# A change to a kernel

A Trainium2 kernel in raw Bass for eight cores. Each change is traced through the code before it is run; then its result is given, and at the end why.

## The inputs

From the reference program:

~~~python
D_MODEL = 1024
BATCH = 8
SEQ = 2048
DEPTH = 4
D_MIX = D_MODEL
EPS = 1e-6
GLA_HEADS = 4
GLA_DV_TOTAL = D_MIX // 2
GLA_DK_TOTAL = GLA_DV_TOTAL // 2
GLA_DK = GLA_DK_TOTAL // GLA_HEADS
GLA_DV = GLA_DV_TOTAL // GLA_HEADS
GLA_LOW_RANK = 16
GLA_GATE_NORM = 16.0
GLA_CHUNK = 64
S5_WIDTH = D_MIX // 4
S5_GROUP = 16
S5_GROUPS = S5_WIDTH // S5_GROUP
S5_STATE = 64
S5_DT_MIN = 1e-3
S5_DT_MAX = 1e-1
RG_WIDTH = D_MIX // 4
RG_HEADS = 4
RG_HEAD_DIM = RG_WIDTH // RG_HEADS
RG_CONV = 4
RG_C = 8.0
D_FF = 2816
FFN_CONV = 3
IN_SIZES = (GLA_DK_TOTAL, GLA_DK_TOTAL, GLA_DV_TOTAL, GLA_DV_TOTAL, GLA_LOW_RANK, S5_WIDTH, RG_WIDTH, RG_WIDTH)
D_IN = 2 * GLA_DK_TOTAL + 2 * GLA_DV_TOTAL + GLA_LOW_RANK + S5_WIDTH + 2 * RG_WIDTH
def setup_inputs(seed: int = 0) -> dict:
    key = jax.random.key(seed)
    ks = jax.random.split(key, 32)
    f32 = jnp.float32
    L = DEPTH
    G, P = S5_GROUPS, S5_STATE
    def nrm(k, shape, scale):
        return scale * jax.random.normal(k, shape, f32)
    def gain(k, shape):
        return 1.0 + 0.02 * jax.random.normal(k, shape, f32)
    a0 = jax.random.uniform(ks[23], (L, RG_WIDTH), f32, 0.9, 0.999)
    return {
        "x": jax.random.normal(ks[0], (BATCH, SEQ, D_MODEL), f32),
        "attn_norm": gain(ks[1], (L, D_MODEL)),
        "w_in": nrm(ks[2], (L, D_MODEL, D_IN), D_MODEL ** -0.5),
        "gla_w_gk_up": nrm(ks[3], (L, GLA_LOW_RANK, GLA_DK_TOTAL), GLA_LOW_RANK ** -0.5),
        "gla_b_gk": nrm(ks[4], (L, GLA_DK_TOTAL), 0.1),
        "gla_norm": gain(ks[5], (L, GLA_DV)),
        "s5_lambda_re": -0.5 + nrm(ks[6], (L, G, P), 0.01),
        "s5_lambda_im": jnp.pi * jnp.arange(P, dtype=f32) + nrm(ks[7], (L, G, P), 0.01),
        "s5_log_dt": jax.random.uniform(ks[8], (L, G), f32, math.log(S5_DT_MIN), math.log(S5_DT_MAX)),
        "s5_b_re": nrm(ks[9], (L, G, P, S5_GROUP), (2 * S5_GROUP) ** -0.5),
        "s5_b_im": nrm(ks[10], (L, G, P, S5_GROUP), (2 * S5_GROUP) ** -0.5),
        "s5_c_re": nrm(ks[11], (L, G, S5_GROUP, P), (2 * P) ** -0.5),
        "s5_c_im": nrm(ks[12], (L, G, S5_GROUP, P), (2 * P) ** -0.5),
        "s5_d": nrm(ks[13], (L, S5_WIDTH), 1.0),
        "s5_w_glu": nrm(ks[14], (L, S5_WIDTH, S5_WIDTH), S5_WIDTH ** -0.5),
        "s5_b_glu": nrm(ks[15], (L, S5_WIDTH), 0.01),
        "s5_norm": gain(ks[16], (L, S5_WIDTH)),
        "rg_conv_w": nrm(ks[17], (L, RG_CONV, RG_WIDTH), RG_CONV ** -0.5),
        "rg_conv_b": nrm(ks[18], (L, RG_WIDTH), 0.01),
        "rg_w_a": nrm(ks[19], (L, RG_HEADS, RG_HEAD_DIM, RG_HEAD_DIM), RG_HEAD_DIM ** -0.5),
        "rg_b_a": nrm(ks[20], (L, RG_WIDTH), 0.01),
        "rg_w_x": nrm(ks[21], (L, RG_HEADS, RG_HEAD_DIM, RG_HEAD_DIM), RG_HEAD_DIM ** -0.5),
        "rg_b_x": nrm(ks[22], (L, RG_WIDTH), 0.01),
        "rg_lambda": jnp.log(a0) - jnp.log1p(-a0),
        "rg_norm": gain(ks[24], (L, RG_WIDTH)),
        "w_out": nrm(ks[25], (L, D_MIX, D_MODEL), D_MIX ** -0.5),
        "mlp_norm": gain(ks[26], (L, D_MODEL)),
        "w_up": nrm(ks[27], (L, D_MODEL, 2 * D_FF), D_MODEL ** -0.5),
        "mlp_conv_w": nrm(ks[28], (L, FFN_CONV, D_FF), FFN_CONV ** -0.5),
        "mlp_conv_b": nrm(ks[29], (L, D_FF), 0.01),
        "w_down": nrm(ks[30], (L, D_FF, D_MODEL), D_FF ** -0.5),
        "final_norm": gain(ks[31], (D_MODEL,)),
    }
~~~

## The kernel

This version passes the check below. Parts that the changes do not touch are left out, as marked.

~~~python
import contextlib
import math
import numpy as np
import concourse.bass as bass
import concourse.mybir as mybir
from concourse.bass_utils import run_bass_kernel_spmd
F32 = mybir.dt.float32
BF16 = mybir.dt.bfloat16
I32 = mybir.dt.int32
ALU = mybir.AluOpType
AF = mybir.ActivationFunctionType
DEPTH = 4
NT = 2048
TB = 512
NBB = 4
DM = 1024
DFF = 2816
NJ = 22
EPS = 1e-6
PI = math.pi
# ... lines 21 to 28 left out
class Steps:
    def __init__(self, handle, names):
        self.h = handle
        self.place = {n: i for i, n in enumerate(names)}
        assert len(self.place) == len(names)
        self.per = len(names)
        self.n = 0
    def at(self, blk, name):
        return blk * self.per + self.place[name] + 1
    def end(self, blk):
        return (blk + 1) * self.per
    def did(self, ins, blk, name):
        assert self.n + 1 == self.at(blk, name), (self.n, blk, name)
        ins.then_inc(self.h, 1)
        self.n += 1
class Loads:
    def __init__(self, handle):
# ... lines 46 to 51 stand in the diff
    LAST0 = NBLK - NBB
    def dram(name, shape, dt=F32, kind="ExternalInput"):
        return nc.dram_tensor(name, shape, dt, kind=kind).ap()
    x_d = dram("x", [DM, NT])
    out_d = dram("out", [DM, NT], kind="ExternalOutput")
    xs_d = nc.dram_tensor("xs", [DM, NT], F32).ap()
    cc_d = dram("cc", [128, NCC])
    id_d = dram("idm", [128, 128])
    seg_d = dram("seg", [128, TB])
    pl_d = dram("pl", [DEPTH, 128, NPL])
    pz_d = dram("pz", [DEPTH, 128, NPS])
    win_d = dram("w_in", [DEPTH, 14, 128, 8, 128])
    wgl_d = dram("w_gl", [DEPTH, 128, 8, 16])
    wv_d = dram("w_v", [DEPTH, 128, 8, 512])
# ... lines 66 to 71 stand in the diff
    wglu_d = dram("wglu", [DEPTH, 256, 256])
    cur = [16512]
    SB_TOP = 229376
    def alloc(name, shape, dt, at=None):
        size = int(np.prod(shape[1:])) * (4 if dt in (F32, I32) else 2)
        off = ((cur[0] if at is None else at) + 31) // 32 * 32
        assert off + size <= SB_TOP, (name, shape, off, size, off + size - SB_TOP)
        t = nc.alloc_sbuf_tensor_at(name, list(shape), dt, offset=off)
        if at is None:
            cur[0] = off + size
        return t, off + size
    def A_(name, shape, dt):
        return alloc(name, shape, dt)[0]
    xb = [A_("xb%d" % i, [128, 8, TB], F32) for i in range(3)]
    AM = A_("AM", [128, 8, TB], BF16)
    AF_ = A_("AF", [128, 8, TB], BF16)
    interm = A_("interm", [128, NJ, TB], BF16)
    upw = [A_("upw%d" % i, [128, 8, 256], BF16) for i in range(3)]
    wdn0 = cur[0]
    wdn = [A_("wdn%d" % i, [128, NJ, 128], BF16) for i in range(2)]
    wv, wv_end = alloc("wv", [128, 8, 512], BF16, at=wdn0)
    assert wv_end <= cur[0]
    wct = [A_("wct%d" % i, [128, 8, 128], BF16) for i in range(4)]
    qkg0 = cur[0]
    qT = A_("qT", [128, 2, TB], BF16)
    kT = A_("kT", [128, 2, TB], BF16)
    gT = A_("gT", [128, 4, TB], BF16)
# ... lines 99 to 102 left out
    uT = A_("uT", [128, 2, TB], BF16)
# ... lines 104 to 113 left out
    U = A_("U", [128, 2, 2, 128], F32)
# ... lines 115 to 144 left out
    identb = A_("identb", [128, 128], BF16)
    onesb = A_("onesb", [128, 128], BF16)
    segb = A_("segb", [128, TB], BF16)
# ... lines 148 to 150 left out
    wgk = A_("wgk_sb", [128, 256], BF16)
    rgw = A_("rgw", [128, 2, 2, 64], BF16)
    wglu = A_("wglu_sb", [128, 2, 256], BF16)
# ... lines 154 to 165 left out
    def SA(name, shape, dt=F32):
# ... lines 167 to 185 left out
    def sem(name):
        return st.enter_context(nc.semaphore(name))
    K8 = range(8)
    INT = ['u0', 'u1', 'x0', 'x1', 'r0', 'r1', 'q0', 'q1', 'k0', 'k1', 'v0', 'v1', 'v2', 'v3', 'g0', 'g1', 'g2', 'g3', 'gl']
    IN_AT = {0: (0, 1), 1: (2, 3), 3: (4, 5), 4: (6, 7), 5: (8, 9), 6: (10, 11), 7: (12, 13), 8: (14, 15), 9: (16, 17), 10: (18,)}
    IN_ACT = ['u0', 'x0', 'r0', 'r1', 'q0', 'k0', 'v0', 'v2', 'g0', 'g1', 'g2', 'g3', 'gl']
    IN_DVE = ['u1', 'x1', 'q1', 'k1', 'v1', 'v3', 'g0', 'g1', 'g2', 'g3']
    nm_act = Steps(sem("nm_act"), [*K8, 'ln', 'ex'])
    nm_pe = Steps(sem("nm_pe"), ['s'])
    nm_dve = Steps(sem("nm_dve"), list(K8))
    ip_pe = Steps(sem("ip_pe"), INT)
    ip_act = Steps(sem("ip_act"), IN_ACT)
    ip_dve = Steps(sem("ip_dve"), IN_DVE)
    rg_pool = Steps(sem("rg_pool"), ['hist', ('hl', 0), ('hl', 1)])
    rg_act = Steps(sem("rg_act"), [(s, k) for k in range(2) for s in ('xcb', 'tr', 'ti', 'ea', 'e2', 'ln', 'ex')]
                   + [('sq', 0), ('sq', 1), 'nln', 'nex'])
    rg_dve = Steps(sem("rg_dve"), [('c%d' % i, 0) for i in range(4)] + [('min', 0), ('m1', 0)] + [('c%d' % i, 1) for i in range(4)]
                   + [('m2', 0), ('scan', 0), ('mul', 0), ('min', 1), ('m1', 1), ('m2', 1), ('scan', 1), ('mul', 1), ('n', 0), ('n', 1)])
    rg_pe = Steps(sem("rg_pe"), [('gr', 0), ('gi', 0), ('gr', 1), ('gi', 1), 'n'])
    s5_dve = Steps(sem("s5_dve"), ['a0', 'a1', 'a2', 'a3', 'a4', 'a5', *[(s, pr) for pr in K8 for s in 'ri'],
                                   'o0', 'o1', 'o2', 'o3', 'o4', 'o5', ('y', 0), ('y', 1), ('gl', 0), ('gl', 1), ('n', 0), ('n', 1)])
    s5_act = Steps(sem("s5_act"), [('gelu', 0), ('gelu', 1), ('th', 0), ('th', 1), ('sq', 0), ('sq', 1), 'ln', 'ex'])
    s5_pe = Steps(sem("s5_pe"), [*[('h', a) for a in range(4)], ('y', 0), ('y', 1), ('glu', 0), ('glu', 1), 'n'])
    s5_pool = Steps(sem("s5_pool"), ['p0', 'p1', 'p2', 'p3', 'cr', 'ci', 's0', ('c', 0), ('c', 1)])
    ga_act = Steps(sem("ga_act"), ['e0', 'e1', 'l0', 'l1', 'r', 'eq0', 'eq1', 'ek0', 'ek1', 'kt0',
                                   *[x for p in range(2) for x in [('V', p, n) for n in K8] + [('sq', 2 * p), ('sq', 2 * p + 1),
                                     ('ln', 2 * p), ('ln', 2 * p + 1), ('ex', 2 * p), ('ex', 2 * p + 1)]]])
    ga_dve = Steps(sem("ga_dve"), ['sc0', 'sc1', 'gm', 'cy', 'gd', 're', 'D0', 'D1', 'q0', 'q1', 'k0', 'k1', 'kt1',
                                   *[x for p in range(2) for x in [('m', 2 * p), ('m', 2 * p + 1)] + [('U', p, n) for n in K8]
                                     + [('stt', 2 * p), ('stt', 2 * p + 1), ('mul', 2 * p), ('mul', 2 * p + 1)]]])
    ga_pe = Steps(sem("ga_pe"), ['gk0', 'gk1', 'tr0', 'tr1', *[x for p in range(2) for x in
                  [('sc', 2 * p), ('sc', 2 * p + 1), ('kv', p), ('O', 2 * p), ('O', 2 * p + 1), ('ss', 2 * p), ('ss', 2 * p + 1)]]])
    op_pe = Steps(sem("op_pe"), list(K8))
    op_dve = Steps(sem("op_dve"), list(K8))
    ff_pe = Steps(sem("ff_pe"), [(s, j) for j in range(NJ) for s in 'ug'] + [('d', i) for i in K8])
    ff_act = Steps(sem("ff_act"), [x for j in range(NJ) for x in ([('gelu', j - 1)] if j else []) + [('c', j), ('i', j)]] + [('gelu', NJ - 1)])
    ff_dve = Steps(sem("ff_dve"), [x for j in range(NJ) for x in ([('tt', j - 1)] if j else []) + [('s1', j), ('s2', j)]] + [('tt', NJ - 1)])
    ff_pool = Steps(sem("ff_pool"), [x for j in range(NJ) for x in ([('cy', j - 1)] if j else []) + [('h', j)]] + [('cy', NJ - 1)])
    fd_dve = Steps(sem("fd_dve"), list(K8))
    cst_dve = Steps(sem("cst_dve"), ['ones', 'eps0', 'eps1', 'eps2', 'hpi', 'ln8', 'lnh', 'kt', 'e5', 's0'])
    su_dve = Steps(sem("su_dve"), ['g0', 'g1', 'g2', 'g3', 'k1', 'k2', 'nb', 'ha', 'hx', 'hg', 'tA', 'clip9', 'w8', 'ang', 'clipT',
                                   'abs9', 'absT', 'B', 'E5r', 'E5', 'Wr', 'W'])
    su_chain = Steps(sem("su_chain"), [0])
    su_act = Steps(sem("su_act"), ['e', 'l', 'dt', 'eA', 'mag', 'sn9', 'snT', 'cs9', 'csT', *[('KT', a) for a in range(4)],
# ... lines 230 to 241 stand in the diff
    rows_by_s = lambda ap: ap.rearrange("p (c s) -> p s c", s=8)
    PLc = lambda l, c, n=1: pl[l % 2][:, c:c + n]
    G_AN, G_MN, G_FN, G_GN, G_S5, G_RG = 0, 8, 16, 24, 25, 27
    R_K1, R_K2, R_NB, R_HA, R_HX, R_HG = 0, 2, 4, 6, 8, 10
    Gc = lambda l, c: gains[l % 2][:, c:c + 1]
    Rc = lambda l, c: rgc[l % 2][:, c:c + 1]
    WCT = 23
    nwct = lambda m, i: WCT * m + i
    IN_W = {n: i for i, n in enumerate([n for n in INT if n[0] != 'v'])}
    up_slot = lambda s, j: (NJ * s + j) % 3
    up_cnt = lambda s, j: (NJ * s + j) // 3 + 1
    dn_cnt = lambda s, i: s * 4 + i // 2 + 1
    ERS = [Aa, T2]
    lastlayer = lambda s: s >= LAST0
    def xload_cnt(m):
        return m // 3 + 1
    NFQ = 2 * NBLK
    NF_ORDER = [LAST0 + 1, LAST0 + 2, LAST0, LAST0 + 3]
    RELOAD = LAST0
# ... lines 261 to 266 stand in the diff
        def mm(out, lhsT, rhs, start, stop, **kw):
            return e.matmul(out, lhsT=lhsT, rhs=rhs, start=start, stop=stop, **kw)
        def norm_sum(q, src):
            if q == 0:
# ... lines 271 to 273 left out
            for k in K8:
                e.wait_ge(nm_act.h, nm_act.at(q, k))
                ins = mm(ps[:, 4, :], onesb[:], src[:, k, :], k == 0, k == 7)
            nm_pe.did(ins, q, 's')
        def in_free(m, c):
            if c >= 0:
                n = INT[c]
                s = ip_dve if n in IN_DVE else ip_act
                e.wait_ge(s.h, s.at(m, n))
        def in_tile(m, c):
            n = INT[c]
            bank = 4 + c % 2
            if c == 0:
                e.wait_ge(nm_dve.h, nm_dve.end(2 * m))
# ... lines 288 to 291 left out
                    e.wait_ge(su_dve.h, su_dve.end(m // NBB))
            if c == 4:
                e.wait_ge(s5_dve.h, s5_dve.at(m, 'a4'))
            else:
# ... lines 296 to 308 stand in the diff
            ip_pe.did(ins, m, n)
        def rg_gates(m, k):
            if k == 0:
                e.wait_ge(lw_l.h, lw_l.after(6 * (m // NBB + 1)))
# ... lines 313 to 316 left out
            for gi in range(2):
                for hl in range(2):
                    ins = mm(ps[QS(hl), 6 + gi, :], rgw[QS(hl), gi, k, :], xcb[QS(hl), :], True, True)
                rg_pe.did(ins, m, (('gr', 'gi')[gi], k))
        def s5_h(m):
            e.wait_ge(ip_act.h, ip_act.at(m, 'x0'))
            e.wait_ge(ip_dve.h, ip_dve.at(m, 'x1'))
            for k in range(2):
                for ri in range(2):
                    off = k * 128 + ri * 64
                    for s in K8:
# ... lines 328 to 379 left out
        def ga_scores(m, p):
            for hl in range(2):
# ... lines 382 to 385 left out
                else:
                    e.wait_ge(ga_dve.h, ga_dve.at(m, ('stt', hl)))
# ... lines 388 to 391 left out
        def ga_kv(m, p):
# ... lines 393 to 397 left out
            for n in K8:
                hh, b = n % 2, n // 2
                for hl in range(2):
                    h = 2 * p + hl
                    ins = mm(ps[QS(hl), 6 + hh, b * 128:(b + 1) * 128], ktok[QS(hh), b, p, QS(hl)],
                             vtok[QS(hh), b, h * 128:(h + 1) * 128], True, True)
            ga_pe.did(ins, m, ('kv', p))
        def ga_out(m, p):
            for hl in range(2):
                h = 2 * p + hl
                e.wait_ge(ga_dve.h, ga_dve.at(m, ('m', h)))
                for b in range(4):
                    tb = slice(b * 128, (b + 1) * 128)
                    mm(ps[:, 4 + hl, tb], vtok[:, b, h * 128:(h + 1) * 128], PT[:, hl, tb], b == 0, False, skip_group_check=True)
                for n in range(1 if m % NBB == 0 else 0, 8):
                    e.wait_ge(ga_act.h, ga_act.at(m, ('V', p, n)))
                    ins = mm(ps[:, 4 + hl, n * 64:(n + 1) * 64], Vb[QS(hl), n, :], qT[QS(hl), p, n * 64:(n + 1) * 64],
                             False, n == 7, skip_group_check=True)
                ga_pe.did(ins, m, ('O', h))
        def ga_ss(m, p):
            e.wait_ge(ga_dve.h, ga_dve.at(m, ('U', p, 7)))
            for hl in range(2):
                h = 2 * p + hl
                e.wait_ge(ga_act.h, ga_act.at(m, ('sq', h)))
                ins = mm(ps[:, 6 + hl, :], onesb[:], AM[:, h, :], True, True)
# ... lines 423 to 429 stand in the diff
                e.wait_ge(s5_dve.h, s5_dve.end(m))
            if i >= 4:
                e.wait_ge(op_dve.h, op_dve.at(m, i - 4))
            for k in K8:
                ins = mm(ps[:, 4 + i % 4, :], wct[w % 4][:, k, :], AM[:, k, :], k == 0, k == 7)
            op_pe.did(ins, m, i)
        def mix_step(m, j):
            if j == 2:
                s5_h(m)
            for c in IN_AT.get(j, ()):
# ... lines 440 to 482 left out
        def setup_wh(l, n):
            k, ri, s4 = n // 4, n // 2 % 2, n % 2
            bank = 6 + n % 2
            if l == 0 and n == 0:
                e.wait_ge(idb_l.h, idb_l.after(1))
            if n >= 2:
                e.wait_ge(su_act.h, su_act.at(l, ('WH', n - 2)))
            for i in range(4):
                ins = mm(ps[:, bank, i * 128:(i + 1) * 128], Wx[:, k, 4 * s4 + i, ri, :], identb[:], True, True)
            su_pe.did(ins, l, ('WH', n))
        def tail_step(s, m, i):
            if i in (0, 1) and m is not None:
                for t in (2, 3, 4) if i == 0 else (5, 6, 7):
                    out_tile(m, t)
            if i == 3 and m is not None:
                norm_sum(2 * m + 1, AF_)
            if m is not None and m % NBB == 3 and m + 1 < NBLK:
# ... lines 500 to 508 left out
                    for n in (5, 6, 7):
                        setup_wh(l, n)
            if i == 6 and m is not None and m + 1 < NBLK:
                norm_sum(2 * m + 2, AM)
# ... lines 513 to 519 stand in the diff
                    e.wait_ge(ff_act.h, ff_act.at(s, ('i', j - 2)))
                elif s > 0:
                    e.wait_ge(fd_dve.h, fd_dve.at(s - 1, 4 + j))
                for k in K8:
                    ins = mm(ps[:, j % 2, :], upw[sl][:, k, 0:128], AF_[:, k, :], k == 0, k == 7)
                ff_pe.did(ins, s, ('u', j))
            else:
                if j >= 2:
                    e.wait_ge(ff_dve.h, ff_dve.at(s, ('tt', j - 2)))
                elif s > 0:
                    e.wait_ge(fd_dve.h, fd_dve.at(s - 1, 6 + j))
                for k in K8:
# ... lines 532 to 538 stand in the diff
                e.wait_ge(ff_dve.h, ff_dve.at(s, ('tt', NJ - 2)))
            elif i >= 4:
                e.wait_ge(fd_dve.h, fd_dve.at(s, i - 4))
            for j in range(NJ):
                if i == 0:
                    e.wait_ge(ff_dve.h, ff_dve.at(s, ('tt', j)))
                ins = mm(ps[:, i % 4, :], wdn[i % 2][:, j, :], interm[:, j, :], j == 0, j == NJ - 1)
            ff_pe.did(ins, s, ('d', i))
        for l in range(1):
            setup_kt(l)
            for n in K8:
                setup_wh(l, n)
        norm_sum(0, AM)
        for s in range(-1, NBLK):
            m = s + 1 if s + 1 < NBLK else None
            for j in range(NJ):
                if s >= 0:
                    up(s, j, 0)
                if m is not None:
# ... lines 558 to 560 left out
                if s == NBLK - 1 and j in (2, 6, 16):
                    n = (2, 6, 16).index(j)
                    norm_sum(NFQ + n, AM)
            for i in K8:
# ... lines 565 to 567 left out
        norm_sum(NFQ + 3, AM)
    @block.scalar
    def scalar_program(e):
# ... lines 571 to 575 left out
        def norm_rstd(q):
            e.wait_ge(nm_pe.h, nm_pe.at(q, 's'))
            if q > 0:
                e.wait_ge(nm_dve.h, nm_dve.end(q - 1))
# ... lines 580 to 582 left out
        def norm1_sq(m):
            e.wait_ge(x_l[m % 3].h, x_l[m % 3].after(xload_cnt(m)))
            if m > 0:
                e.wait_ge(op_pe.h, op_pe.end(m - 1))
            norm_sq(2 * m, xb[m % 3], AM)
        def norm2_sq(m):
            e.wait_ge(op_dve.h, op_dve.end(m))
            if m > 0:
                e.wait_ge(ff_pe.h, ff_pe.at(m - 1, ('g', NJ - 1)))
            norm_sq(2 * m + 1, xb[m % 3], AF_)
        def nf_sq(n):
            f = NF_ORDER[n]
            q = NFQ + n
            if n == 0:
                e.wait_ge(op_pe.h, op_pe.end(NBLK - 1))
                e.wait_ge(fd_dve.h, fd_dve.end(f))
            else:
                e.wait_ge(nm_pe.h, nm_pe.at(q - 1, 's'))
                if f == RELOAD:
                    e.wait_ge(x_l[nf_buf[f]].h, x_l[nf_buf[f]].after(xload_cnt(LAST0 + 1) + 1))
                elif f == NBLK - 1:
                    e.wait_ge(fd_dve.h, fd_dve.end(f))
            norm_sq(q, xb[nf_buf[f]], AM)
        def evict(m, n, out):
            e.wait_ge(ip_pe.h, ip_pe.at(m, n))
            c = INT.index(n)
            return act(out, ps[:, 4 + c % 2, :], AF.Copy)
        def ev(m, n):
            c = INT.index(n)
            bank = ps[:, 4 + c % 2, :]
            e.wait_ge(ip_pe.h, ip_pe.at(m, n))
# ... lines 614 to 632 left out
            else:
                e.wait_ge(rg_pe.h, rg_pe.at(m, ('gi', 1)))
                ins = e.copy(out=gkl[0:16, :], in_=ps[0:16, 4 + c % 2, :])
            ip_act.did(ins, m, n)
        def rg_xcb(m, k):
            e.wait_ge(rg_dve.h, rg_dve.at(m, ('c3', k)))
            if k == 1:
                e.wait_ge(rg_pe.h, rg_pe.at(m, ('gi', 0)))
            rg_act.did(e.copy(out=xcb[:], in_=XC[:, k, :]), m, ('xcb', k))
        def rg_tanh(m, k):
            l = m // NBB
            if k == 1:
                e.wait_ge(rg_dve.h, rg_dve.at(m, ('mul', 0)))
                e.wait_ge(rg_pool.h, rg_pool.at(m, ('hl', 0)))
            e.wait_ge(rg_pe.h, rg_pe.at(m, ('gr', k)))
            rg_act.did(act(T1[:], ps[:, 6, :], AF.Tanh, scale=0.5, bias=Rc(l, R_HA + k)), m, ('tr', k))
            e.wait_ge(rg_pe.h, rg_pe.at(m, ('gi', k)))
# ... lines 650 to 672 left out
        def mix_sq(m):
            e.wait_ge(ip_pe.h, ip_pe.end(m))
# ... lines 675 to 689 left out
        def mix_rstd(m):
# ... lines 691 to 693 left out
            e.wait_ge(rg_pool.h, rg_pool.at(m, ('hl', 1)))
# ... lines 695 to 712 left out
        def ga_v(m, p):
            for n in K8:
# ... lines 715 to 721 left out
                src = U[:, p, (n + 1) % 2, :]
# ... lines 723 to 802 left out
        def up_pre(s, j):
# ... lines 804 to 806 left out
            e.wait_ge(ff_pe.h, ff_pe.at(s, ('u', j)))
# ... lines 808 to 821 left out
        def setup_step(l, n):
            P = l % 2
            if n == 0:
                e.wait_ge(pl_l[P].h, pl_l[P].after(l // 2 + 1))
                if l >= 2:
                    e.wait_ge(fd_dve.h, fd_dve.end(NBB * l - 5))
# ... lines 828 to 849 left out
        def setup_evict(l, first, last):
            if first < 0:
                e.wait_ge(su_pe.h, su_pe.at(l, 'KT'))
                e.wait_ge(cst_dve.h, cst_dve.end(0))
                for a in range(4):
                    rows = slice(32 * a, 32 * a + 32)
# ... lines 856 to 861 left out
        def tail_step(s, m, i):
            if m is not None and m % NBB == 3 and m + 1 < NBLK:
# ... lines 864 to 870 left out
            if m is not None and i == 2:
                norm2_sq(m)
            elif m is not None and i == 3:
                norm_rstd(2 * m + 1)
            elif m is not None and m + 1 < NBLK and i == 5:
# ... lines 876 to 881 stand in the diff
        norm1_sq(0)
        norm_rstd(0)
        for s in range(-1, NBLK):
            m = s + 1 if s + 1 < NBLK else None
# ... lines 886 to 891 stand in the diff
                        setup_step(m // NBB + 1, j - 14)
                if s == NBLK - 1 and j in (2, 6, 16):
                    n = (2, 6, 16).index(j)
                    nf_sq(n)
                    norm_rstd(NFQ + n)
            if s >= 0:
                gelu(s, NJ - 1)
            for i in K8:
                tail_step(s, m, i)
        nf_sq(3)
        norm_rstd(NFQ + 3)
    @block.vector
    def vector_program(e):
        def tt_(out, in0, in1, op):
            return e.tensor_tensor(out=out, in0=in0, in1=in1, op=op)
        def ts_(out, in0, s1, s2, op0, op1=None):
            if s2 is None:
# ... lines 909 to 928 left out
        def ev(m, n):
            c = INT.index(n)
            bank = ps[:, 4 + c % 2, :]
            e.wait_ge(ip_pe.h, ip_pe.at(m, n))
# ... lines 933 to 964 left out
        def rg_scan(m, k):
# ... lines 966 to 969 left out
            if m % NBB > 0:
                e.wait_ge(rg_pool.h, rg_pool.at(m - 1, ('hl', k)))
# ... lines 972 to 1037 left out
        def ga_scan(m):
            e.wait_ge(sgb_l.h, sgb_l.after(1))
# ... lines 1040 to 1067 left out
        def ga_mask(m, p):
            for hl in range(2):
                h = 2 * p + hl
                e.wait_ge(ga_pe.h, ga_pe.at(m, ('sc', h)))
                if p == 1:
                    e.wait_ge(ga_pe.h, ga_pe.at(m, ('O', hl)))
# ... lines 1074 to 1099 left out
        def out_add(m, i):
            e.wait_ge(op_pe.h, op_pe.at(m, i))
# ... lines 1102 to 1174 left out
        def tt_up(s, j):
            e.wait_ge(ff_act.h, ff_act.at(s, ('gelu', j)))
            e.wait_ge(ff_pe.h, ff_pe.at(s, ('g', j)))
            ff_dve.did(tt_(interm[:, j, :], cv[j % 2][:], ps[:, 2 + j % 2, :], ALU.mult), s, ('tt', j))
        def down_add(s, i):
            e.wait_ge(ff_pe.h, ff_pe.at(s, ('d', i)))
# ... lines 1181 to 1183 left out
        def setup_step(l, n):
            P = l % 2
            gn, rc = gains[P], rgc[P]
            def after():
                if state['last'] is not None:
                    e.wait_ge(*state['last'])
# ... lines 1190 to 1210 left out
            if n == 0:
                e.wait_ge(pl_l[P].h, pl_l[P].after(l // 2 + 1))
                e.wait_ge(cst_l.h, cst_l.after(1))
# ... lines 1214 to 1271 left out
            elif n == 5:
                e.wait_ge(pz_l.h, pz_l.after(l + 1))
# ... lines 1274 to 1319 left out
        def tail_step(s, m, i):
# ... lines 1321 to 1323 left out
            if m is not None and m % NBB == 3 and m + 1 < NBLK:
                if i in (1, 2):
                    setup_step(m // NBB + 1, 7 + i)
            if m is not None and i == 3:
                norm(2 * m + 1, xb[m % 3], AF_, m // NBB, G_MN)
            elif m is not None and m + 1 < NBLK and i == 6:
                norm(2 * m + 2, xb[(m + 1) % 3], AM, (m + 1) // NBB, G_AN)
        def nf(n):
            f = NF_ORDER[n]
            X = xb[nf_buf[f]]
            norm(NFQ + n, X, X, f // NBB, G_FN)
# ... lines 1335 to 1337 left out
        norm(0, xb[0], AM, 0, G_AN)
        for s in range(-1, NBLK):
            m = s + 1 if s + 1 < NBLK else None
            for j in range(NJ):
                if s >= 0:
                    taps(s, j)
                if m is not None:
                    mix_step(m, j)
                    if m % NBB == 3 and m + 1 < NBLK and j >= 14:
                        setup_step(m // NBB + 1, j - 14)
                if s == NBLK - 1 and j in (2, 6, 16):
                    nf((2, 6, 16).index(j))
            if s >= 0:
                tt_up(s, NJ - 1)
            for i in K8:
                if s >= 0:
                    down_add(s, i)
                tail_step(s, m, i)
# ... lines 1356 to 1410 stand in the diff
                e.wait_ge(ff_dve.h, ff_dve.at(s, ('s2', j - 2)))
            elif s > 0:
                e.wait_ge(ff_dve.h, ff_dve.end(s - 1))
            if s % NBB == 0:
# ... lines 1415 to 1419 left out
        def keep(s, j):
            e.wait_ge(ff_act.h, ff_act.at(s, ('c', j)))
            e.wait_ge(ff_pool.h, ff_pool.at(s, ('h', j)))
            ff_pool.did(e.tensor_copy(out=carry[:, j, :], in_=us[j % 2][:, TB:TB + 2]), s, ('cy', j))
        def tt(out, in0, in1, op, m, name):
            s5_pool.did(e.tensor_tensor(out=out, in0=in0, in1=in1, op=op), m, name)
        def mix_step(m, j):
            if j == 0:
# ... lines 1428 to 1431 left out
                else:
                    e.wait_ge(rg_dve.h, rg_dve.end(m - 1))
                    ins = e.tensor_copy(out=rx[:, :, 0:3], in_=rx[:, :, TB:TB + 3])
                rg_pool.did(ins, m, 'hist')
            elif j == 5:
                e.wait_ge(s5_dve.h, s5_dve.at(m, ('i', 7)))
                gr, gi, tc, ts = [t[:, :, 63] for t in (Gr, Gi, Tc, Ts)]
                tt(gct[:, 0, :], gr, tc, ALU.mult, m, 'p0')
                tt(gct[:, 1, :], gi, ts, ALU.mult, m, 'p1')
                tt(gct[:, 2, :], gr, ts, ALU.mult, m, 'p2')
                tt(gct[:, 3, :], gi, tc, ALU.mult, m, 'p3')
# ... lines 1443 to 1455 left out
            elif j == 6:
                e.wait_ge(rg_dve.h, rg_dve.at(m, ('scan', 0)))
                rg_pool.did(e.tensor_copy(out=hlast[:, 0:1], in_=T1[:, TB - 1:TB]), m, ('hl', 0))
            elif j == 10:
# ... lines 1460 to 1515 stand in the diff
                        zero_wx(l)
                        layer_loads(l)
    @block.sync
    def sync_program(e):
        xv = x_d.rearrange("(k p) t -> p k t", p=128)
        sv = xs_d.rearrange("(k p) t -> p k t", p=128)
        ov = out_d.rearrange("(k p) t -> p k t", p=128)
        tk = lambda s: slice((s % NBB) * TB, (s % NBB + 1) * TB)
# ... lines 1524 to 1526 left out
                e.wait_ge(ff_act.h, ff_act.end(NBB * (l - 1) - 1))
            e.dma_start(out=pl[l % 2][:], in_=pl_d[l]).then_inc(pl_l[l % 2].h, 16)
        def load_pz(l):
# ... lines 1530 to 1535 stand in the diff
        for m in range(min(3, NBLK)):
# ... lines 1537 to 1563 stand in the diff
def host_prep(inputs):
    f = lambda n: np.ascontiguousarray(np.asarray(inputs[n], dtype=np.float32))
    cc = np.zeros((128, NCC), np.float32)
    s = np.arange(128)[:, None]
# ... lines 1568 to 1571 left out
    seg = np.broadcast_to((np.arange(TB) % 64 != 0).astype(np.float32)[None, :], (128, TB))
    pl = np.zeros((DEPTH, 128, NPL), np.float32)
    pz = np.zeros((DEPTH, 128, NPS), np.float32)
    def tile_vec(v, nt):
        return v.reshape(DEPTH, nt, 128).transpose(0, 2, 1)
    pl[:, :, PL_AN:PL_AN + 8] = tile_vec(f('attn_norm'), 8)
    pl[:, :, PL_MN:PL_MN + 8] = tile_vec(f('mlp_norm'), 8)
    pl[:, :, PL_FN:PL_FN + 8] = np.broadcast_to(f('final_norm').reshape(8, 128).T[None], (DEPTH, 128, 8))
# ... lines 1580 to 1584 left out
    pl[:, :, PL_RCW:PL_RCW + 8] = f('rg_conv_w').reshape(DEPTH, 4, 2, 128).transpose(0, 3, 2, 1).reshape(DEPTH, 128, 8)
# ... lines 1586 to 1590 left out
    pl[:, :, PL_MCW:PL_MCW + 66] = f('mlp_conv_w').reshape(DEPTH, 3, NJ, 128).transpose(0, 3, 2, 1).reshape(DEPTH, 128, 66)
    pl[:, :, PL_MCB:PL_MCB + NJ] = tile_vec(f('mlp_conv_b'), NJ)
    def SL(a):
        sh = a.shape
        a = a.reshape((DEPTH, 8, 2, 64) + sh[3:])
# ... lines 1596 to 1610 left out
    return dict(cc=cc, idm=np.eye(128, dtype=np.float32), seg=np.ascontiguousarray(seg), pl=pl, pz=pz, w_in=w_in,
                w_gl=tiles(win, 1536, 1, 16)[:, 0], w_v=tiles(win, 512, 1, 512)[:, 0], w_out=tiles(f('w_out'), 0, 8, 128),
                w_up=w_up, w_down=tiles(f('w_down'), 0, 8, 128), wgk=f('gla_w_gk_up'), rwa=f('rg_w_a'), rwx=f('rg_w_x'),
                wglu=f('s5_w_glu'))
# ... lines 1615 to 1628 left out
~~~

## The check

Each version is built for the chip and then run in the instruction-level simulator with its race detector on. The run must end, and the outputs must be finite and agree with the reference within bounds. A version can fail by a data race, a semaphore race, a deadlock, NaN or inf, wrong values, a read of memory that it has not written, or a refusal by the build. The simulator fills memory that was never written with NaN and refuses most reads of bytes that still belong to an earlier tile.

## Change 1, to the kernel above

~~~diff
--- before.py
+++ after.py
@@ -46,6 +46,17 @@
         self.h = handle
     def after(self, count):
         return 16 * count
+class Ring:
+    def __init__(self, handles, depth, wide):
+        self.soft, self.hard = handles[:depth], handles[depth:]
+        self.depth, self.wide = depth, wide
+    def sig(self, n):
+        return Loads((self.soft if n < self.wide else self.hard)[n % self.depth])
+    def landed(self, n):
+        count = n // self.depth + 1
+        if n >= self.wide:
+            count -= len(range(n % self.depth, self.wide, self.depth))
+        return self.sig(n).h, 16 * count
 def build_program(nlayers=DEPTH):
     nc = bass.Bass("TRN2", target_bir_lowering=False)
     NBLK = NBB * nlayers
@@ -66,6 +77,13 @@
     wout_d = dram("w_out", [DEPTH, 8, 128, 8, 128])
     wup_d = dram("w_up", [DEPTH, NJ, 128, 8, 256])
     wdn_d = dram("w_down", [DEPTH, 8, 128, NJ, 128])
+    low = lambda name, shape: nc.dram_tensor(name, shape, BF16).ap()
+    win_b = low("win_b", [DEPTH, 14, 128, 8, 128])
+    wgl_b = low("wgl_b", [DEPTH, 128, 8, 16])
+    wv_b = low("wv_b", [DEPTH, 128, 8, 512])
+    wout_b = low("wout_b", [DEPTH, 8, 128, 8, 128])
+    wup_b = low("wup_b", [DEPTH, NJ, 128, 8, 256])
+    wdn_b = low("wdn_b", [DEPTH, 8, 128, NJ, 128])
     wgk_d = dram("wgk", [DEPTH, 16, 256])
     rwa_d = dram("rwa", [DEPTH, 4, 64, 64])
     rwx_d = dram("rwx", [DEPTH, 4, 64, 64])
@@ -230,12 +248,15 @@
                                    *[('WH', n) for n in K8]])
     su_pe = Steps(sem("su_pe"), ['KT', *[('WH', n) for n in K8]])
     su_pool = Steps(sem("su_pool"), ['Wx0'])
-    cst_l, idb_l, sgb_l, pz_l, lw_l, wv_l, st_l = [Loads(sem(n)) for n in ("cst_l", "idb_l", "sgb_l", "pz_l", "lw_l", "wv_l", "st_l")]
+    cst_l, idb_l, sgb_l, pz_l, lw_l, st_l = [Loads(sem(n)) for n in ("cst_l", "idb_l", "sgb_l", "pz_l", "lw_l", "st_l")]
+    low_l = Loads(sem("low_l"))
     pl_l = [Loads(sem("pl_l%d" % i)) for i in range(2)]
     x_l = [Loads(sem("x_l%d" % i)) for i in range(3)]
-    wct_l = [Loads(sem("wct_l%d" % i)) for i in range(4)]
-    up_l = [Loads(sem("up_l%d" % i)) for i in range(3)]
-    dn_l = [Loads(sem("dn_l%d" % i)) for i in range(2)]
+    ring = lambda name, depth, wide: Ring([sem("%s_%d" % (name, i)) for i in range(2 * depth)], depth, wide)
+    wct_l = ring("wct_l", 4, NBB * 23)
+    up_l = ring("up_l", 3, NBB * NJ)
+    dn_l = ring("dn_l", 2, NBB * 8)
+    wv_l = ring("wv_l", 1, NBB)
     bcl = lambda ap, n: ap.unsqueeze(2).broadcast_to([ap.shape[0], ap.shape[1], n])
     QS = lambda hl: slice(hl * 64, (hl + 1) * 64)
     by_s = lambda k: uT[:, k, :].rearrange("p (s c) -> p s c", s=8)
@@ -261,6 +282,43 @@
     nf_buf = {LAST0: (LAST0 + 1) % 3, LAST0 + 1: (LAST0 + 1) % 3, LAST0 + 2: (LAST0 + 2) % 3, LAST0 + 3: (LAST0 + 3) % 3}
     st_cnt = lambda s: s + 1
     out_cnt = lambda n: LAST0 + 1 + n + 1
+    def load(e, sig, out, in_):
+        e.dma_start(out=out, in_=in_).then_inc(sig.h, 16)
+    def load_wct(e, m, i):
+        w = nwct(m, i)
+        l = m // NBB
+        if w >= 4:
+            pm, pi = (w - 4) // WCT, (w - 4) % WCT
+            if pi < 15:
+                e.wait_ge(ip_pe.h, ip_pe.at(pm, [n for n in INT if n[0] != 'v'][pi]))
+            else:
+                e.wait_ge(op_pe.h, op_pe.at(pm, pi - 15))
+        t = wct[w % 4]
+        if i < 14:
+            load(e, wct_l.sig(w), t[:], (win_b if l else win_d)[l][i])
+        elif i == 14:
+            load(e, wct_l.sig(w), t[:, :, 0:16], (wgl_b if l else wgl_d)[l])
+        else:
+            load(e, wct_l.sig(w), t[:], (wout_b if l else wout_d)[l][i - 15])
+    def load_wv(e, m):
+        if m >= 2:
+            e.wait_ge(ff_pe.h, ff_pe.end(m - 2))
+        load(e, wv_l.sig(m), wv[:], (wv_b if m >= NBB else wv_d)[m // NBB])
+    def load_up(e, s, j):
+        sl = up_slot(s, j)
+        g = NJ * s + j - 3
+        if g >= 0:
+            e.wait_ge(ff_pe.h, ff_pe.at(g // NJ, ('g', g % NJ)))
+        load(e, up_l.sig(NJ * s + j), upw[sl][:], (wup_b if s >= NBB else wup_d)[s // NBB][j])
+    def load_dn(e, s, i):
+        if i >= 2:
+            e.wait_ge(ff_pe.h, ff_pe.at(s, ('d', i - 2)))
+        elif s + 1 < NBLK:
+            e.wait_ge(ip_pe.h, ip_pe.at(s + 1, 'v3'))
+        else:
+            e.wait_ge(ff_pe.h, ff_pe.end(s - 1))
+        load(e, dn_l.sig(8 * s + i), wdn[i % 2][:], (wdn_b if s >= NBB else wdn_d)[s // NBB][i])
+    NLOW = 24 + NJ + 8
     block = st.enter_context(nc.Block())
     @block.tensor
     def tensor_program(e):
@@ -296,13 +354,13 @@
                 in_free(m, c - 2)
             if n[0] == 'v':
                 if n == 'v0':
-                    e.wait_ge(wv_l.h, wv_l.after(m + 1))
+                    e.wait_ge(*wv_l.landed(m))
                 tb = int(n[1])
                 for k in K8:
                     ins = mm(ps[:, bank, :], AM[:, k, tb * 128:(tb + 1) * 128], wv[:, k, :], k == 0, k == 7)
             else:
                 w = nwct(m, IN_W[n])
-                e.wait_ge(wct_l[w % 4].h, wct_l[w % 4].after(w // 4 + 1))
+                e.wait_ge(*wct_l.landed(w))
                 M = 16 if n == 'gl' else 128
                 for k in K8:
                     ins = mm(ps[0:M, bank, :], wct[w % 4][:, k, 0:M], AM[:, k, :], k == 0, k == 7)
@@ -423,7 +481,7 @@
                 ga_pe.did(ins, m, ('ss', h))
         def out_tile(m, i):
             w = nwct(m, 15 + i)
-            e.wait_ge(wct_l[w % 4].h, wct_l[w % 4].after(w // 4 + 1))
+            e.wait_ge(*wct_l.landed(w))
             if i == 0:
                 e.wait_ge(ga_dve.h, ga_dve.end(m))
                 e.wait_ge(rg_dve.h, rg_dve.end(m))
@@ -513,7 +571,7 @@
         def up(s, j, part):
             sl = up_slot(s, j)
             if part == 0:
-                e.wait_ge(up_l[sl].h, up_l[sl].after(up_cnt(s, j)))
+                e.wait_ge(*up_l.landed(NJ * s + j))
                 if j == 0:
                     e.wait_ge(nm_dve.h, nm_dve.end(2 * s + 1))
                 if j >= 2:
@@ -532,7 +590,7 @@
                     ins = mm(ps[:, 2 + j % 2, :], upw[sl][:, k, 128:256], AF_[:, k, :], k == 0, k == 7)
                 ff_pe.did(ins, s, ('g', j))
         def down(s, i):
-            e.wait_ge(dn_l[i % 2].h, dn_l[i % 2].after(dn_cnt(s, i)))
+            e.wait_ge(*dn_l.landed(8 * s + i))
             if i < 2:
                 e.wait_ge(ff_act.h, ff_act.at(s, ('i', NJ - 2 + i)))
             elif i == 2:
@@ -876,6 +934,16 @@
                 norm1_sq(m + 1)
             elif m is not None and m + 1 < NBLK and i == 6:
                 norm_rstd(2 * m + 2)
+        xv = x_d.rearrange("(k p) t -> p k t", p=128)
+        sv = xs_d.rearrange("(k p) t -> p k t", p=128)
+        tk = lambda s: slice((s % NBB) * TB, (s % NBB + 1) * TB)
+        def spill(s):
+            e.wait_ge(fd_dve.h, fd_dve.end(s))
+            e.dma_start(out=sv[:, :, tk(s)], in_=xb[s % 3][:]).then_inc(st_l.h, 16)
+        def fetch(s):
+            e.wait_ge(st_l.h, st_l.after(st_cnt(s - 3)))
+            src = xv if s < NBB else sv
+            e.dma_start(out=xb[s % 3][:], in_=src[:, :, tk(s)]).then_inc(x_l[s % 3].h, 16)
         for n in range(10):
             setup_step(0, n)
         setup_evict(0, -1, 8)
@@ -886,6 +954,10 @@
             for j in range(NJ):
                 if s >= 0:
                     up_pre(s, j)
+                if j == 2 and 1 <= s <= LAST0 + 1:
+                    spill(s - 1)
+                if j == 12 and 1 <= s <= LAST0 + 1 and s + 2 < NBLK:
+                    fetch(s + 2)
                 if m is not None:
                     mix_step(m, j)
                     if m % NBB == 3 and m + 1 < NBLK and j >= 14:
@@ -1356,55 +1428,27 @@
         nf(3)
     @block.gpsimd
     def pool_program(e):
-        def load(sig, out, in_):
-            e.dma_start(out=out, in_=in_).then_inc(sig.h, 16)
         def layer_loads(l):
             if l > 0:
                 e.wait_ge(ga_pe.h, ga_pe.at(NBB * l - 1, 'gk1'))
-            load(lw_l, wgk[0:16, :], wgk_d[l])
+            load(e, lw_l, wgk[0:16, :], wgk_d[l])
             for gi, wd in enumerate((rwa_d, rwx_d)):
                 src = wd[l].rearrange("(k hl) i j -> hl i k j", hl=2)
                 for hl in range(2):
-                    load(lw_l, rgw[QS(hl), gi, :, :], src[hl])
-            load(lw_l, wglu[:], wglu_d[l].rearrange("(k p) c -> p k c", p=128))
+                    load(e, lw_l, rgw[QS(hl), gi, :, :], src[hl])
+            load(e, lw_l, wglu[:], wglu_d[l].rearrange("(k p) c -> p k c", p=128))
         def zero_wx(l):
             if l > 0:
                 e.wait_ge(ga_dve.h, ga_dve.end(NBB * l - 1))
             su_pool.did(e.memset(Wx[:], 0.0), l, 'Wx0')
-        def load_wct(m, i):
-            w = nwct(m, i)
-            l = m // NBB
-            if w >= 4:
-                pm, pi = (w - 4) // WCT, (w - 4) % WCT
-                if pi < 15:
-                    e.wait_ge(ip_pe.h, ip_pe.at(pm, [n for n in INT if n[0] != 'v'][pi]))
-                else:
-                    e.wait_ge(op_pe.h, op_pe.at(pm, pi - 15))
-            t = wct[w % 4]
-            if i < 14:
-                load(wct_l[w % 4], t[:], win_d[l][i])
-            elif i == 14:
-                load(wct_l[w % 4], t[:, :, 0:16], wgl_d[l])
-            else:
-                load(wct_l[w % 4], t[:], wout_d[l][i - 15])
-        def load_wv(m):
-            if m >= 2:
-                e.wait_ge(ff_pe.h, ff_pe.end(m - 2))
-            load(wv_l, wv[:], wv_d[m // NBB])
-        def load_up(s, j):
-            sl = up_slot(s, j)
-            g = NJ * s + j - 3
-            if g >= 0:
-                e.wait_ge(ff_pe.h, ff_pe.at(g // NJ, ('g', g % NJ)))
-            load(up_l[sl], upw[sl][:], wup_d[s // NBB][j])
-        def load_dn(s, i):
-            if i >= 2:
-                e.wait_ge(ff_pe.h, ff_pe.at(s, ('d', i - 2)))
-            elif s + 1 < NBLK:
-                e.wait_ge(ip_pe.h, ip_pe.at(s + 1, 'v3'))
-            else:
-                e.wait_ge(ff_pe.h, ff_pe.end(s - 1))
-            load(dn_l[i % 2], wdn[i % 2][:], wdn_d[s // NBB][i])
+        def lower(l, n):
+            groups = [(win_d, win_b, 14), (wgl_d, wgl_b, 1), (wv_d, wv_b, 1), (wout_d, wout_b, 8), (wup_d, wup_b, NJ), (wdn_d, wdn_b, 8)]
+            for wide, narrow, count in groups:
+                if n < count:
+                    a, b = (wide[l], narrow[l]) if count == 1 else (wide[l][n], narrow[l][n])
+                    load(e, low_l, b.rearrange("p k c -> p (k c)"), a.rearrange("p k c -> p (k c)"))
+                    return
+                n -= count
         def hist(s, j):
             u = us[j % 2]
             if j >= 2:
@@ -1460,56 +1504,70 @@
                 e.wait_ge(rg_dve.h, rg_dve.at(m, ('scan', 1)))
                 rg_pool.did(e.tensor_copy(out=hlast[:, 1:2], in_=T1[:, TB - 1:TB]), m, ('hl', 1))
         PRE = 4
-        load(idb_l, identb[:], id_d)
-        load(sgb_l, segb[:], seg_d)
+        load(e, idb_l, identb[:], id_d)
+        load(e, sgb_l, segb[:], seg_d)
         layer_loads(0)
         zero_wx(0)
         for i in range(4):
-            load_wct(0, i)
+            load_wct(e, 0, i)
         for s in range(-1, NBLK):
             m = s + 1 if s + 1 < NBLK else None
             if m is not None:
-                load_wv(m)
+                if m < NBB:
+                    load_wv(e, m)
             for j in range(NJ):
+                if s % NBB != 2 and j < 18 and (s + 1) // NBB + 1 < nlayers:
+                    lower((s + 1) // NBB + 1, 18 * ((s + 1) % NBB) + j)
                 if s >= 0:
                     if j > 0:
                         keep(s, j - 1)
                     hist(s, j)
                     if s == 0 and j == 0:
-                        load_up(0, 2)
+                        load_up(e, 0, 2)
                     elif j + 2 < NJ:
-                        load_up(s, j + 2)
+                        if s < NBB:
+                            load_up(e, s, j + 2)
                     elif s + 1 < NBLK:
-                        load_up(s + 1, j + 2 - NJ)
+                        if s + 1 < NBB:
+                            load_up(e, s + 1, j + 2 - NJ)
                 if m is not None:
                     mix_step(m, j)
                     done = [n for c in IN_AT.get(j - 1, ()) for n in [INT[c]] if n[0] != 'v']
                     for n in done:
-                        load_wct(m, IN_W[n] + 4)
+                        if m < NBB:
+                            load_wct(e, m, IN_W[n] + 4)
                 if j == 9 and s >= 0:
-                    load_dn(s, 0)
-                    load_dn(s, 1)
+                    if s < NBB:
+                        load_dn(e, s, 0)
+                    if s < NBB:
+                        load_dn(e, s, 1)
             if s >= 0:
                 keep(s, NJ - 1)
             if s == -1:
-                load_up(0, 0)
-                load_up(0, 1)
+                load_up(e, 0, 0)
+                load_up(e, 0, 1)
             for i in K8:
                 if i in (0, 1) and m is not None:
                     for t in ((0, 1) if i == 0 else ()):
-                        load_wct(m, 19 + t)
+                        if m < NBB:
+                            load_wct(e, m, 19 + t)
                 if m is not None:
                     if i == 0:
-                        load_wct(m, 21)
+                        if m < NBB:
+                            load_wct(e, m, 21)
                     elif i == 1:
-                        load_wct(m, 22)
+                        if m < NBB:
+                            load_wct(e, m, 22)
                         if m + 1 < NBLK:
-                            load_wct(m + 1, 0)
+                            if m + 1 < NBB:
+                                load_wct(e, m + 1, 0)
                     elif i == 2 and m + 1 < NBLK:
                         for t in (1, 2, 3):
-                            load_wct(m + 1, t)
+                            if m + 1 < NBB:
+                                load_wct(e, m + 1, t)
                 if s >= 0 and i < 6:
-                    load_dn(s, i + 2)
+                    if s < NBB:
+                        load_dn(e, s, i + 2)
                 if m is not None and m % NBB == 3 and m + 1 < NBLK:
                     l = m // NBB + 1
                     if i == 0:
@@ -1530,6 +1588,14 @@
             if l > 0:
                 e.wait_ge(rg_dve.h, rg_dve.at(NBB * l - 1, ('mul', 1)))
             e.dma_start(out=pz[:], in_=pz_d[l]).then_inc(pz_l.h, 16)
+        def store_out(n):
+            f = NF_ORDER[n]
+            e.wait_ge(nm_dve.h, nm_dve.end(NFQ + n))
+            e.dma_start(out=ov[:, :, tk(f)], in_=xb[nf_buf[f]][:]).then_inc(st_l.h, 16)
+        def reload():
+            e.wait_ge(st_l.h, st_l.after(out_cnt(0)))
+            b = nf_buf[RELOAD]
+            e.dma_start(out=xb[b][:], in_=sv[:, :, tk(RELOAD)]).then_inc(x_l[b].h, 16)
         e.dma_start(out=cst[:], in_=cc_d).then_inc(cst_l.h, 16)
         load_pl(0)
         load_pz(0)
@@ -1537,27 +1603,48 @@
             e.dma_start(out=xb[m][:], in_=xv[:, :, tk(m)]).then_inc(x_l[m].h, 16)
         if nlayers > 1:
             load_pl(1)
-        for s in range(NBLK):
-            if s <= LAST0:
-                e.wait_ge(fd_dve.h, fd_dve.end(s))
-                e.dma_start(out=sv[:, :, tk(s)], in_=xb[s % 3][:]).then_inc(st_l.h, 16)
-                if s + 3 < NBLK:
-                    e.wait_ge(st_l.h, st_l.after(st_cnt(s)))
-                    src = xv if s + 3 < NBB else sv
-                    e.dma_start(out=xb[s % 3][:], in_=src[:, :, tk(s + 3)]).then_inc(x_l[s % 3].h, 16)
+        for s in range(-1, NBLK):
+            m = s + 1 if s + 1 < NBLK else None
+            if m is not None and m >= NBB:
+                load_wv(e, m)
+            for j in range(NJ):
+                if s >= NBB and j + 2 < NJ:
+                    load_up(e, s, j + 2)
+                elif s + 1 >= NBB and s + 1 < NBLK and j + 2 >= NJ:
+                    load_up(e, s + 1, j + 2 - NJ)
+                if m is not None and m >= NBB:
+                    for n in [INT[c] for c in IN_AT.get(j - 1, ())]:
+                        if n[0] != 'v':
+                            load_wct(e, m, IN_W[n] + 4)
+                if j == 9 and s >= NBB:
+                    load_dn(e, s, 0)
+                    load_dn(e, s, 1)
+                if s >= 0 and s % NBB == 2 and j == 15 and s // NBB + 1 < nlayers:
+                    load_pz(s // NBB + 1)
+                if s == NBLK - 1 and j in (4, 9, 18):
+                    store_out((4, 9, 18).index(j))
+                if s == NBLK - 1 and j == 10:
+                    reload()
+            for i in K8:
+                if m is not None and m >= NBB and i == 0:
+                    for t in (19, 20, 21):
+                        load_wct(e, m, t)
+                elif m is not None and i == 1:
+                    if m >= NBB:
+                        load_wct(e, m, 22)
+                    if m + 1 < NBLK and (m + 1) % NBB == 0:
+                        e.wait_ge(low_l.h, low_l.after(NLOW * ((m + 1) // NBB)))
+                    if m + 1 < NBLK and m + 1 >= NBB:
+                        load_wct(e, m + 1, 0)
+                elif m is not None and i == 2 and m + 1 < NBLK and m + 1 >= NBB:
+                    for t in (1, 2, 3):
+                        load_wct(e, m + 1, t)
+                if s >= NBB and i < 6:
+                    load_dn(e, s, i + 2)
             l = s // NBB + 1
-            if s % NBB == 1 and l < nlayers:
-                load_pz(l)
-            if s % NBB == 3 and l >= 1 and l + 1 < nlayers:
+            if s >= 0 and s % NBB == 3 and l + 1 < nlayers:
                 load_pl(l + 1)
-        for n in range(4):
-            f = NF_ORDER[n]
-            e.wait_ge(nm_dve.h, nm_dve.end(NFQ + n))
-            e.dma_start(out=ov[:, :, tk(f)], in_=xb[nf_buf[f]][:]).then_inc(st_l.h, 16)
-            if n == 0:
-                e.wait_ge(st_l.h, st_l.after(out_cnt(0)))
-                b = nf_buf[RELOAD]
-                e.dma_start(out=xb[b][:], in_=sv[:, :, tk(RELOAD)]).then_inc(x_l[b].h, 16)
+        store_out(3)
         e.wait_ge(st_l.h, st_l.after(out_cnt(3)))
     st.close()
     return nc
~~~

### Trace

1. Hunks in order.
 - `Ring`: per-slot load semaphores, split `soft` (loads n below `wide`) and `hard`.
 - `low(...)`: six bf16 DRAM copies of the weights.
 - Semaphores: `low_l` added; `wct_l`, `up_l`, `dn_l`, `wv_l` become rings of 8, 6, 4 and 2 handles.
 - `load`, `load_wct`, `load_wv`, `load_up`, `load_dn` take an engine and read bf16 copies from layer 1 on; `NLOW` is 54.
 - TensorE waits use `landed(n)`.
 - ScalarE gains `spill(s - 1)` at j 2 and `fetch(s + 2)` at j 12, on `st_l` and `x_l`.
 - GpSimd gains `lower`, and keeps weight loads for blocks below 4 only.
 - Sync loses the spill loop, gains `store_out`, `reload` and all later weight loads.

2. Ring counts. `wct_l` has depth 4 and wide 92. For n = 92 the slot is 0, the count is 24, and 23 soft loads are subtracted, giving 1, wait 16. `up_l` has depth 3 and wide 88: n = 88 is slot 1, 30 minus 29 is 1; n = 90 is slot 0, 31 minus 30 is 1. `dn_l`: n = 32 gives 17 minus 16. `wv_l`: n = 4 gives 5 minus 4. Each hard semaphore's first wait is 16, matching its first hard load. These counts agree.

3. Are the casts legal? `load(e, low_l, b.rearrange(...), a.rearrange(...))` is DRAM fp32 to DRAM bf16 on GpSimd. The Trainium skill's page on DMA ties a cast to the GpSimd queue, so this is the right engine. Sync's loads of the bf16 copies in layers 1 to 3 are bf16 to bf16. `spill`, `fetch`, `store_out` and `reload` are fp32 to fp32. No cast reaches Sync or ScalarE.

4. Is every copy written before it is read? 14 + 1 + 1 + 8 + 22 + 8 = 54. Blocks s = -1, 0, 1 issue n = 0..17, 18..35, 36..53 for layer 1; s = 3, 4, 5 do layer 2; s = 7, 8, 9 do layer 3. At s = 11 the layer would be 4 and the guard stops it. Sync's first read of a copy is `load_wct(e, 4, 0)` at s = 2, i = 1, after `low_l.after(54)`, value 864. `load_wv(e, 4)` at s = 3 and `load_up(e, 4, 0)` at s = 3, j = 20 follow it. Coverage is complete, provided 864 means the first 54 copies.

5. Does 864 mean that? The next increment on `low_l` comes from `lower(2, 0)` at s = 3, j = 0 on GpSimd. Among what GpSimd must pass first, from the end of s = 2: `keep(2, 21)` waits `ff_act`; `zero_wx(1)` waits `ga_dve.end(3)`; `layer_loads(1)` waits `ga_pe` 'gk1' of block 3; `load_dn(e, 2, 7)` waits `ff_pe` ('d', 5) of s = 2. In the printed lines, none needs Sync to have left its 864 wait: the weights it guards, `load_wct(e, 4, 0)` onward, are first consumed by TensorE in `in_tile(4, 0)` at s = 3. Sync's `load_pz(1)` stands before the wait. So `lower(2, 0)` may increment `low_l` while Sync still waits, and nothing makes GpSimd wait for copies 0 to 53. The Trainium skill's DMA page says DMAs on one queue complete in no guaranteed order and that two in flight on one semaphore can fill each other's count. The value 864 can therefore be met with a layer 1 copy still missing. The same shape recurs at 1728 with layer 3's first copy at s = 7. In likely timing layer 1's copies landed a block earlier, but no wait proves it.

6. ScalarE's spill and fetch. At s = 1: `spill(0)` waits `fd_dve.end(0)` and stores `xb[0]`; `fetch(3)` waits `st_cnt(0)` = 1, value 16, then loads `xb[0]`. At s = 7: spill 6, fetch 9 waits 7 stores, buffer 0 both times. At s = 13: spill 12, fetch 15 waits 13 stores, value 208. Each next spill stands behind the previous fetch's wait on the same engine, so no second store is in flight. `norm1_sq(s + 2)` in the tail at i = 5 waits `x_l`. This part closes on `e.wait_ge(st_l.h, st_l.after(st_cnt(s - 3)))`.

7. The output stores on the same `st_l`. `out_cnt(0)` = 12 + 1 + 0 + 1 = 14, value 224. At s = 15 Sync runs `store_out` at j = 4, 9 and 18, and `reload()` at j = 10. So `store_out(0)` and `store_out(1)` are both issued before `reload` waits for 224. Before them `st_l` is 208: `fetch(15)` saw 208, and `store_out(0)` waits on `nm_dve` for a norm that follows it on ScalarE.

8. Does anything make store 0 land before store 1 begins? `store_out(1)` waits only `nm_dve.end(NFQ + 1)`, the norm of block 14, whose squares wait on `nm_pe`, not on any store. No wait on `st_l` lies between the two stores. The total can reach 240, and 224 could be met by 16 increments from store 1, or a mixture, if nothing between the two proved store 0 finished. The removed loop placed the 224 wait inside `if n == 0`, before store 1 existed; that placement is gone.

9. What the 224 wait guards: `NF_ORDER[0]` = 13, `nf_buf[13]` = 13 % 3 = 1, and `nf_buf[RELOAD]` = 1. `reload` writes `xb[1]`, which store 0 reads. The doubt stays with the semaphore value.

10. Remaining order on Sync, for a deadlock. `load_dn(e, s, 0)` at j = 9 waits 'v3' of block s + 1, issued at j = 7. The tail loads 19 to 21 wait `op_pe` 0 to 2, and 22 waits 3, while TensorE's tail issues tiles 2 to 4 then 5 to 7; each needs a load issued earlier. `store_out(0)` at j = 4 waits on a norm at j = 2, and `store_out(2)` at j = 18 on one at j = 16 that needs the reload at j = 10. `load_pz(l)` at j = 15 waits on ('mul', 1), whose exact trip is in lines left out. No cycle appears in what is printed.

11. Weighing. Casts, ring counts, copy coverage and the spill chain close. One wait does not: the `low_l` total, which later copies may satisfy; `st_l` at 224, with two stores by one engine and no wait on `st_l` between, is a doubt. The first is a wait that different increments can meet, so a semaphore race is the expected first report; a data race on the bf16 copies is the less likely name for it.

Verdict before the run: it fails with a semaphore race (chance of passing: 10 in 100).

### Result

The version failed with a semaphore race.

~~~text
SemaphoreRace: SP (I-40443) waits for semaphore $136 low_l >= 1728, which can be met by Pool (I-38214) (incremented it to 1168), Pool (I-38219) (incremented it to 1184), Pool (I-38225) (incremented it to 1200), Pool (I-38231) (incremented it to 1216), Pool (I-38237) (incremented it to 1232), Pool (I-38243) (incremented it to 1248), Pool (I-38257) (incremented it to 1264), Pool (I-38265) (incremented it to 1280), Pool (I-38277) (incremented it to 1296), Pool (I-38283) (incremented it to 1312), Pool (I-38289) (incremented it to 1328), Pool (I-38297) (incremented it to 1344), Pool (I-38303) (incremented it to 1360), Pool (I-38309) (incremented it to 1376), Pool (I-38315) (incremented it to 1392), Pool (I-38321) (incremented it to 1408), Pool (I-38327) (incremented it to 1424), Pool (I-38333) (incremented it to 1440), Pool (I-38362) (incremented it to 1456), Pool (I-38368) (incremented it to
~~~

## Trying a fix

Step 5 names it: SP's `low_l >= 1728` can count copies of `lower(3, …)` for missing layer 2 copies. The cut message lists Pool increments from 1168, layer 2's n = 18. Each layer needs its own count. Steps 7 to 9 name a like doubt on `st_l` at 224, removed too.

~~~diff
--- before.py
+++ after.py
@@ -250,5 +250,6 @@
     su_pool = Steps(sem("su_pool"), ['Wx0'])
     cst_l, idb_l, sgb_l, pz_l, lw_l, st_l = [Loads(sem(n)) for n in ("cst_l", "idb_l", "sgb_l", "pz_l", "lw_l", "st_l")]
-    low_l = Loads(sem("low_l"))
+    low_l = {l: Loads(sem("low_l%d" % l)) for l in range(1, DEPTH)}
+    ot_l = Loads(sem("ot_l"))
     pl_l = [Loads(sem("pl_l%d" % i)) for i in range(2)]
     x_l = [Loads(sem("x_l%d" % i)) for i in range(3)]
@@ -1447,5 +1448,5 @@
                 if n < count:
                     a, b = (wide[l], narrow[l]) if count == 1 else (wide[l][n], narrow[l][n])
-                    load(e, low_l, b.rearrange("p k c -> p (k c)"), a.rearrange("p k c -> p (k c)"))
+                    load(e, low_l[l], b.rearrange("p k c -> p (k c)"), a.rearrange("p k c -> p (k c)"))
                     return
                 n -= count
@@ -1592,5 +1593,5 @@
             f = NF_ORDER[n]
             e.wait_ge(nm_dve.h, nm_dve.end(NFQ + n))
-            e.dma_start(out=ov[:, :, tk(f)], in_=xb[nf_buf[f]][:]).then_inc(st_l.h, 16)
+            e.dma_start(out=ov[:, :, tk(f)], in_=xb[nf_buf[f]][:]).then_inc((ot_l if n else st_l).h, 16)
         def reload():
             e.wait_ge(st_l.h, st_l.after(out_cnt(0)))
@@ -1634,5 +1635,6 @@
                         load_wct(e, m, 22)
                     if m + 1 < NBLK and (m + 1) % NBB == 0:
-                        e.wait_ge(low_l.h, low_l.after(NLOW * ((m + 1) // NBB)))
+                        low = low_l[(m + 1) // NBB]
+                        e.wait_ge(low.h, low.after(NLOW))
                     if m + 1 < NBLK and m + 1 >= NBB:
                         load_wct(e, m + 1, 0)
@@ -1646,5 +1648,5 @@
                 load_pl(l + 1)
         store_out(3)
-        e.wait_ge(st_l.h, st_l.after(out_cnt(3)))
+        e.wait_ge(ot_l.h, ot_l.after(3))
     st.close()
     return nc
~~~

Each layer's semaphore now receives exactly 54 increments, so 864 means every copy has landed. `st_l` ends at 224, 13 spills and store 0, so `reload` cannot count a later store; `ot_l` gets 48 from stores 1 to 3 before the end. Three more semaphores are taken, and the message's number $136 leaves room below 256. The remaining risk is a fault behind the first, such as a load order or a deadlock in left-out lines. Chance of passing: 85 in 100.

The patched version passed the check.

The run confirms that the version with both changes passes; it was not run on a chip. The patch cures the fault: 864 on a layer's own semaphore needs all 54 copies of that layer. It adds no wait and gives up no overlap, only three more semaphores. The `ot_l` split was never run alone, so the pass does not prove that it was needed for the check.

## Why change 1 failed

Here, a DMA increment that the wait does not count is safe only when it is ordered after the wait or after the increments that the wait counted. `lower(3, 0)` is ordered after neither. The printed part of the message reaches only layer 2's own copies, up to 1456; layer 3's totals lie above 1728, so that its copies are the uncounted ones is read from the code. The Trainium skill's DMA page supplies the other half: DMAs in flight on one semaphore can fill each other's count. Before the change there was no `low_l`; the weights that are now copied went straight to SBUF, each load on its slot's semaphore. By that page a chip could read an unwritten copy; not run.

The trace in hindsight. The forecast was right. Step 5 decided it by naming the 1728 recurrence, but it argued from 864, which likely holds. After layer 1's copies GpSimd still issues ring loads such as `load_up(e, 2, j)`. TensorE waits for them, and GpSimd waits for TensorE, before `lower(2, 0)`. By the same DMA page a semaphore write lands after every earlier write of its DMA engine, so those loads vouch for the copies. None follows layer 2's copies of s = 4 and 5, where the printed list starts.

Step 1 overstates one hunk: GpSimd keeps `layer_loads` for every layer, so not all later weight loads moved to Sync.

Steps 7 to 9 raise a doubt on `st_l`. In the first kernel the 224 wait inside `if n == 0` stood before the next store. The patched version leaves 13 spills and store 0 on `st_l`, so 224 is exact, and the last three stores are waited for at 48 on `ot_l`. No message named `st_l`, so that the checker would have reported it is not shown.

The pass settles the casts, ring counts and deadlock doubts for the simulator only. Step 10 rested partly on left-out lines.

To carry over. When one semaphore counts several batches of DMAs and a wait takes a running total, check whether the next batch can be issued before that wait is passed and before the earlier batch is known to have landed; if so, give each batch its own semaphore, or order the next batch after the wait or after the earlier batch's landing.
